# A change to a kernel

A Trainium2 kernel in raw Bass. Each change is traced through the code before it is run; then its result is given, and at the end why.

## The inputs

From the reference program:

~~~python
D_MODEL = 1024
BATCH = 1
SEQ = 256
DEPTH = 1
DEC_BATCH = 8
DEC_SEQ = 4
PAST_LEN = 2048
PAGE_SIZE = 128
D_MIX = D_MODEL
W_RWKV = D_MIX // 2
N_R = 64
H_R = W_RWKV // N_R
LORA_W = D_MODEL // 16
LORA_A = D_MODEL // 16
LORA_G = D_MODEL // 8
R_PROJ = 3 * W_RWKV + LORA_W + LORA_A + LORA_G
GN_EPS = 64e-5
W_GDN = D_MIX - W_RWKV
D_G = 128
H_G = W_GDN // D_G
GDN_CONV_DIM = 3 * W_GDN
CONV_W = 4
G_PROJ = GDN_CONV_DIM + W_GDN + 2 * H_G
P_TOT = R_PROJ + G_PROJ
GDN_CHUNK = 64
N_MEM = 256
H_X = 4
D_X = D_MODEL // H_X
N_EXPERTS = 32
TOP_K = 4
D_FF = D_MODEL
SWIGLU_LIMIT = 7.0
SWIGLU_ALPHA = 1.702
MOE_BLOCK = 128
RMS_EPS = 1e-6
kernel_name = 'hymba_rwkv7_gdn_memx_moe_step'
F32 = jnp.float32
~~~

The reference program's inputs, by name, type and shape:

~~~text
x_prompt: float32 [1, 256, 1024]
x_sample: float32 [8, 4, 1024]
mem_prompt: float32 [1, 256, 1024]
state_rwkv: float32 [1, 8, 8, 64, 64]
state_rwkv_shift: float32 [1, 8, 1792]
state_gdn: float32 [1, 8, 4, 128, 128]
state_gdn_conv: float32 [1, 8, 3, 1536]
cache_mem_k: float32 [1, 8, 256, 4, 256]
cache_mem_v: float32 [1, 8, 256, 4, 256]
norm_mix: float32 [1, 1024]
w_in: float32 [1, 1024, 3848]
mu_shift: float32 [1, 1792]
w0: float32 [1, 512]
w2_decay: float32 [1, 64, 512]
a0: float32 [1, 512]
a2_iclr: float32 [1, 64, 512]
g2_gate: float32 [1, 128, 512]
k_k: float32 [1, 512]
k_a: float32 [1, 512]
r_k: float32 [1, 8, 64]
lnx_w: float32 [1, 512]
lnx_b: float32 [1, 512]
conv_w: float32 [1, 4, 1536]
a_log: float32 [1, 4]
dt_bias: float32 [1, 4]
gdn_norm_w: float32 [1, 128]
w_out: float32 [1, 1024, 1024]
norm_cross: float32 [1, 1024]
norm_mem: float32 [1, 1024]
wq_x: float32 [1, 1024, 1024]
wk_x: float32 [1, 1024, 1024]
wv_x: float32 [1, 1024, 1024]
wo_x: float32 [1, 1024, 1024]
norm_ffn: float32 [1, 1024]
router_w: float32 [1, 1024, 32]
router_b: float32 [1, 32]
w1_e: float32 [1, 32, 1024, 2048]
b1_e: float32 [1, 32, 2048]
w2_e: float32 [1, 32, 1024, 1024]
b2_e: float32 [1, 32, 1024]
final_norm: float32 [1024]
~~~

## The kernel

This version passes the check below. Parts that the changes do not touch are left out, as marked.

~~~python
from contextlib import ExitStack
import concourse.bass as bass
from concourse import mybir
F32 = mybir.dt.float32
I32 = mybir.dt.int32
ALU = mybir.AluOpType
ACT = mybir.ActivationFunctionType
AXX = mybir.AxisListType.X
P = 128
D = 1024
KC = D // P
TP, NB, TS = 256, 8, 4
NS = NB * TS
T = TP + NS
TILES = [(0, P), (P, P), (TP, NS)]
HR, NR = 8, 64
HG, DG = 4, 128
PAIRS = HR * NR // P
# ... lines 19 to 25 left out
CR = 64
NCR = TP // CR
RW = 1 + TP + NB * (1 + TS)
GW = CW - 1 + TP + NB * (CW - 1 + TS)
NM = 256
# ... lines 31 to 40 left out
        self.sem, self.n = sem, 0
# ... lines 42 to 67 left out
        ps = outer.enter_context(nc.psum_tensor("ps", [P, 8, 512], F32))
        ident = sb(outer, "ident", [P, P])
# ... lines 70 to 85 left out
        sem = semaphores(self.nc, self.outer, "ah")
# ... lines 87 to 133 left out
def mix_heads(nc, a, out, ahead, sb, ps, ident, ones, x, g8, eps, m, st):
# ... lines 135 to 150 left out
    m.plast = sb(st, "plast", [P, PAIRS, NCR + NB])
    m.be = sb(st, "be", [P, NCR * PAIRS, CR])
    m.ka = sb(st, "ka", [P, NCR * PAIRS, CR])
    m.ar = sb(st, "ar", [P, NCR * PAIRS, 2, CR])
# ... lines 155 to 157 left out
    m.v_c = sb(st, "v_c", [P, 18, NR])
    m.xm = sb(st, "xm", [P, R_TILES, T])
    m.qk = m.xm[:, 0:8, :].rearrange("p (j h) t -> p j h t", j=2)
# ... lines 161 to 187 left out
WC = CW - 1 + TP + NB * (CW - 1 + TS)
# ... lines 189 to 191 left out
        self.kind, self.i, self.group, self.at, self.n = kind, i, group, at, n
# ... lines 193 to 196 left out
        at = 0
# ... lines 198 to 209 left out
def front(nc, a, out, sb, ps, ident, ones, x, g8, eps, m):
    with ExitStack() as st:
        sem = semaphores(nc, st, "in")
        lvl, tri, tr64, tr4, stri, head64, blk4, bm4 = m.lvl, m.tri, m.tr64, m.tr4, m.stri, m.head64, m.blk4, m.bm4
        vec, sc, xm = m.vec, m.sc, m.xm
# ... lines 215 to 218 left out
        vrow = sb(st, "vrow", [V_ROWS, P])
        rc = sb(st, "rc", [P, R_PROJ + CONV])
        row = rc[0:1 + NB, 0:R_PROJ]
        prev, cvr, shr = rc[0:NS, 0:R_PROJ], rc[0:NB * NJ, 0:CONV], rc[NB * NJ:NS, 0:R_PROJ]
        h_tm = m.kvb[:, 0:3 * D].rearrange("p (i d) -> p i d", i=3)
        memx = rc[:, 0:2 * D].rearrange("p (i d) -> p i d", i=2)
        junk = m.hTm[:, :, :].rearrange("p c n -> p (c n)").rearrange("p (i n) -> p i n", i=2)
        stat = m.stat
        sprev = sb(st, "sprev", [P, R_TILES, NB])
        cprev = sb(st, "cprev", [P, C_TILES, NB * NJ])
        last = sb(st, "last", [P, R_TILES, 1 + NB])
        lastc = sb(st, "lastc", [P, C_TILES, (1 + NB) * NJ])
        ba = sb(st, "ba", [P, T])
        w2x = sb(st, "w2x", [65, HR * NR])
        a2 = sb(st, "a2", [P, HR * NR])
        g2 = sb(st, "g2", [P, HR * NR])
        dtb = sb(st, "dtb", [P, 2, HG])
        x_in = [sem(f"x_in{i}") for i in range(3)]
        vec_in, mix_in, small_in, tail_in = sem("vec_in"), sem("mix_in"), sem("small_in"), sem("tail_in")
        x_sq, x_root, x_h, x_turned, cleared = (sem(n) for n in ("x_sq", "x_root", "x_h", "x_turned", "cleared"))
        x_kept_by = [sem("x_kept_v"), sem("x_kept_a")]
        x_chain = Count(sem("x_chain"))
        w_in = [sem(f"w_in{i}") for i in range(NG)]
        masks = Count(sem("masks"))
        cols, seq = pieces()
        w_view = a["w_in"][0].rearrange("(p c) n -> p c n", c=KC)
        def load_w(eng, g):
            c0, n = cols[g]
            eng.dma_start(wst[g % NG][:, :, 0:n], w_view[:, :, c0:c0 + n]).then_inc(w_in[g % NG], 16)
        pr = sb(st, "pr", [P, 4, RW])
        pg = sb(st, "pg", [P, 4, GW])
        dif = sb(st, "dif", [P, 2, RW - 1])
        thx = sb(st, "thx", [65, T])
        sg = sb(st, "sg", [P, T])
        wl = sb(st, "wl", [P, 3, HR * NR])
        rkc = sb(st, "rkc", [P, PAIRS])
        v_s = sb(st, "v_s", [P, 2, 2, 2 * NS])
        cwh = sb(st, "cwh", [P, 48])
        gm = sb(st, "gm", [P, HG * NB])
        nrm = sb(st, "nrm", [P, 2, WC])
        once = sb(st, "once", [P, NS])
        first = sb(st, "first", [P, 2, P])
        rw3 = sb(st, "rw3", [P, 3 * PAIRS * T])
        pc, px, pi, av, kk, tmp = (part[:, j * PAIRS * T:(j + 1) * PAIRS * T].rearrange("p (q t) -> p q t", q=PAIRS)
                                   for part in (m.kvb, rw3) for j in range(3))
        cv = m.kvb[:, 0:C_TILES * WC].rearrange("p (i w) -> p i w", i=C_TILES)
# ... lines 265 to 270 stand in the diff
            return ap.rearrange(axis, b=NB)
        prj, ev, pads, mixed, convd = (sem(n) for n in ("prj", "ev", "pads", "mixed", "convd"))
        turned, turned_ok = sem("turned"), sem("turned_ok")
        th_ready, z_done, z_t, wl_ready = (sem(n) for n in ("th", "z", "z_t", "wl"))
        a_done, a_t, sq_ready, ss_done, root, sg_t = (sem(n) for n in ("a", "a_t", "sq", "ss", "root", "sg_t"))
        g_done, gate_ok, cs_done, p_ready, kk_done, k_ok = (sem(n) for n in ("g", "gate", "cs", "p", "kk", "k"))
        rkk, bonus, bonus_used, ka_ok = (sem(n) for n in ("rkk", "bonus", "bonus_used", "ka_ok"))
        v_turned, v_kept, v_spread = sem("v_turned"), sem("v_kept"), sem("v_spread")
        rows_t, moved, stored = sem("rows_t"), sem("moved"), sem("stored")
        bt, x_ok, ex, ln, gs, gc, gm_ok, egc = (sem(n) for n in ("bt", "x", "ex", "ln", "gs", "gc", "gm", "egc"))
        th_v, sq, sqd, gss, groot, inv_ok, spread, n_ok, zth = (
            sem(n) for n in ("th_v", "gsq", "sqd", "gss", "groot", "inv_ok", "spread", "n_ok", "zth"))
        mem_in, mem_sq, mem_root, mem_h, mem_t, mem_ok = (
            sem(f"mem_{n}") for n in ("in", "sq", "root", "h", "turned", "ok"))
        d, z = Count(sem("dve_chain")), Count(sem("zeroed"))
        with nc.Block() as block:
            @block.sync
            def _(sp):
                xp = a["x_prompt"][0].rearrange("(i p) d -> i p d", p=P)
                for i in range(2):
                    sp.dma_start(x[:, i, :], xp[i]).then_inc(x_in[i], 16)
                sp.dma_start(x[:NS, 2, :], a["x_sample"].rearrange("b t d -> (b t) d")).then_inc(x_in[2], 16)
                load_w(sp, 0)
                sp.dma_start(g8[:, 0, :], a["norm_mix"][0].rearrange("(p c) -> p c", c=KC)).then_inc(mix_in, 16)
                rows = [("mu_shift", V_MU, 14), ("a0", V_A0, 4), ("k_k", V_KK, 4), ("k_a", V_KA, 4),
                        ("r_k", V_RK, 4), ("lnx_w", V_LW, 4), ("lnx_b", V_LB, 4), ("conv_w", V_CW, 48),
                        ("gdn_norm_w", V_GN, 1)]
                for name, r0, n in rows:
                    src = a[name][0]
                    src = (src.rearrange("h n -> (h n)") if name == "r_k" else
                           src.rearrange("w n -> (w n)") if name == "conv_w" else src)
                    sp.dma_start(vrow[r0:r0 + n, :], src.rearrange("(r p) -> r p", p=P)).then_inc(vec_in, 16)
                sp.dma_start(cvr, a["state_gdn_conv"][0].rearrange("b j n -> (b j) n")).then_inc(vec_in, 16)
                sp.wait_ge(cleared, 1)
                sp.dma_start(shr, a["state_rwkv_shift"][0]).then_inc(vec_in, 16)
                load_w(sp, 1)
                for i, n in ((1, "norm_cross"), (2, "norm_mem"), (3, "norm_ffn")):
                    sp.dma_start(g8[:, i, :], a[n][0].rearrange("(p c) -> p c", c=KC)).then_inc(small_in, 16)
                load_w(sp, 2)
                sp.dma_start(w2x[0:64, :], a["w2_decay"][0]).then_inc(tail_in, 16)
                sp.dma_start(w2x[64:65, :], a["w0"]).then_inc(tail_in, 16)
                sp.dma_start(a2[64:P, :], a["a2_iclr"][0]).then_inc(tail_in, 16)
                sp.dma_start(g2[:, :], a["g2_gate"][0]).then_inc(tail_in, 16)
                sp.dma_start(dtb[:, 0, :], a["dt_bias"][0].partition_broadcast(P)).then_inc(tail_in, 16)
                sp.dma_start(dtb[:, 1, :], a["a_log"][0].partition_broadcast(P)).then_inc(tail_in, 16)
                sp.wait_ge(turned, 2)
                sp.dma_start(memx, a["mem_prompt"][0].rearrange("(i p) d -> p i d", p=P)).then_inc(mem_in, 16)
# ... lines 318 to 323 stand in the diff
                sp.wait_ge(prj, 1 + max(t for t, q in enumerate(seq) if q.group == 13))
                for p in range(PAIRS):
                    for h in range(2):
                        sp.dma_start(m.stage_c[NR * h:NR * h + NR, p],
                                     a["state_rwkv"][0, :, 2 * p + h].rearrange("b v k -> v b k")).then_inc(m.stage_in, 16)
                sp.wait_ge(prj, 1 + max(t for t, q in enumerate(seq) if q.group == 14))
                m.kv.load(sp, 0)
                sp.wait_ge(stored, 32)
            @block.gpsimd
            def _(pool):
                def keep(ap, pattern, base, cm):
                    masks.step(pool, nc.gpsimd.affine_select(ap, ap, pattern, ALU.is_ge, 0.0, base, cm))
                masks.step(pool, nc.gpsimd.memset(eps[:, 0:1], RMS_EPS))
                masks.step(pool, nc.gpsimd.memset(eps[:, 1:2], GN_EPS))
                masks.step(pool, nc.gpsimd.memset(ident[:], 1.0))
                masks.step(pool, nc.gpsimd.affine_select(ident[:], ident[:], [[-1, P]], ALU.is_equal, 0.0, 0, 1))
                nc.gpsimd.memset(rc[0:NS, CONV:R_PROJ], 0.0).then_inc(cleared, 1)
                nc.gpsimd.memset(pr[:, :, 0:1], 0.0).then_inc(pads, 1)
                pool.wait_ge(pads, 1)
                nc.gpsimd.memset(pg[:, :, 0:NJ], 0.0).then_inc(pads, 1)
                pool.wait_ge(pads, 2)
                nc.gpsimd.memset(thx[64:65, :], 1.0).then_inc(pads, 1)
                pool.wait_ge(pads, 3)
                for ap in (ones[:], blk4[:], tri[:], stri[:], tr64[:, :, :], tr4[:, :, :], bm4[:, :, :]):
                    masks.step(pool, nc.gpsimd.memset(ap, 1.0))
                for ap in (lvl[:, :, :], head64[:]):
                    masks.step(pool, nc.gpsimd.memset(ap, 0.0))
                keep(tri[:], [[1, P]], 0, -1)
                keep(stri[:], [[1, P]], -1, -1)
                for mk in (tr64, tr4):
                    keep(mk[:, 0, :], [[1, P]], -1, -1)
                    keep(mk[:, 1, :], [[1, P]], 0, -1)
                keep(tr64[:, :, 64:], [[0, 2], [0, 64]], -64, 1)
                for j in range(2):
                    v = tr4[:, j, :].rearrange("p (b t) -> p b t", t=TS)
                    keep(v, [[-TS, P // TS], [0, TS]], 0, 1)
                v = blk4[:].rearrange("p (b t) -> p b t", t=TS)
                keep(v, [[-TS, P // TS], [0, TS]], 0, 1)
                keep(v, [[TS, P // TS], [0, TS]], TS - 1, -1)
                keep(bm4[:, :, :], [[-32, 4], [-4, NB]], 0, 1)
                keep(bm4[:, :, :], [[32, 4], [4, NB]], 3, -1)
                for j in range(2):
                    masks.step(pool, nc.gpsimd.memset(head64[64 * j:64 * j + 64, 64 * j:64 * j + 64], 1.0))
                for lv in range(7):
                    B = 1 << lv
                    v = lvl[:, lv, :].rearrange("p (j h b) -> p j h b", h=2, b=B)[:, :, 1, :]
# ... lines 370 to 375 left out
                pool.wait_ge(p_ready, 3 * 4 + 3)
                pool.wait_ge(k_ok, 1)
                nc.gpsimd.tensor_tensor(m.ka[:, :, :].rearrange("r (c p) t -> r p c t", p=PAIRS),
                                        xk[:, :, 0:TP].rearrange("r p (c t) -> r p c t", t=CR),
                                        pi[:, :, 0:TP].rearrange("r p (c t) -> r p c t", t=CR), ALU.mult).then_inc(ka_ok, 1)
# ... lines 381 to 386 left out
            def _(pe):
# ... lines 388 to 431 left out
                def rate():
                    pe.wait_ge(turned_ok, 3)
                    for p in pairs:
                        if p == 3:
                            pe.wait_ge(z_t, 1)
                        nc.tensor.matmul(ps[:, p, 0:T], a2[64:P, p * P:(p + 1) * P], xm[64:P, 12, :], start=True,
                                         stop=True).then_inc(a_done, 1)
                def key_squares():
                    pe.wait_ge(masks.sem, masks.n)
                    pe.wait_ge(sq_ready, 1)
                    for p, b in enumerate((4, 5, 0, 1)):
                        pe.wait_ge(*((z_t, 3) if p < 2 else (a_t, p - 1)))
                        nc.tensor.matmul(ps[:, b, 0:T], head64[:], tmp[:, p, :], start=True, stop=True).then_inc(ss_done, 1)
                def gates():
                    pe.wait_ge(sg_t, 1)
                    for p in pairs:
                        pe.wait_ge(*((a_t, p + 3) if p < 2 else (root, p - 1)))
                        nc.tensor.matmul(ps[:, 2 + p, 0:T], g2[:, p * P:(p + 1) * P], sg[:, :], start=True,
                                         stop=True).then_inc(g_done, 1)
                def decay_sums():
                    pe.wait_ge(wl_ready, 3)
                    pe.wait_ge(root, 4)
                    for p in pairs:
                        if p >= 2:
                            pe.wait_ge(gate_ok, p - 1)
                        for i in range(2):
                            ins = nc.tensor.matmul(ps[:, p, 256 * i:256 * i + 256], wl[:, i, p * P:(p + 1) * P],
                                                   tr64[:, :, :], start=True, stop=True)
                        ins.then_inc(cs_done, 1)
                    pe.wait_ge(gate_ok, 3)
                    for p in pairs:
                        ins = nc.tensor.matmul(ps[:, 4, 64 * p:64 * p + 64], wl[:NS, 2, p * P:(p + 1) * P],
                                               tr4[:NS, :, 0:NS], start=True, stop=True)
                    ins.then_inc(cs_done, 1)
                def bonuses():
                    for p, b in enumerate((5, 0, 1, 2)):
                        pe.wait_ge(*((p_ready, 3 * p) if p else (gate_ok, 4)))
                        pe.wait_ge(rkk, p + 1)
                        nc.tensor.matmul(ps[:, b, 0:T], head64[:], tmp[:, p, :], start=True, stop=True).then_inc(bonus, 1)
                def turn_ba():
                    pe.wait_ge(ev, 15)
                    pe.wait_ge(p_ready, 12)
                    for i in range(2):
                        nc.tensor.matmul(ps[:, 3, 8 * i:8 * i + 8], ba[:, P * i:P * i + P], once[:, 0:8], start=True, stop=True)
                    for h in range(HG):
# ... lines 477 to 493 stand in the diff
                    for p in pairs:
                        r = slice(64 * (p % 2), 64 * (p % 2) + 64)
                        ins = nc.tensor.matmul(ps[r, 0, (p // 2) * P:(p // 2) * P + P], v_s[:, p // 2, p % 2, :], ident[:],
                                               start=True, stop=True)
                    ins.then_inc(v_turned, 1)
                def gate_sums():
                    pe.wait_ge(gs, 1)
                    nc.tensor.matmul(ps[:, 3, 0:8], tri[:], sc[:, S_G, 0:8], start=True, stop=True)
                    nc.tensor.matmul(ps[:, 3, 8:9], tr4[:, 1, :], sc[:, S_G, 8:9], start=True, stop=True)
                    nc.tensor.matmul(ps[:, 3, 16:24], ones[:], sc[:, S_G, 0:8], start=True, stop=True)
                    nc.tensor.matmul(ps[:, 3, 24:25], blk4[:], sc[:, S_G, 8:9], start=True, stop=True)
                    nc.tensor.matmul(ps[:, 3, 32:64], ones[:], gm[:, :], start=True, stop=True).then_inc(gc, 1)
                def turn_rows():
                    pe.wait_ge(ev, 14)
                    pe.wait_ge(mem_ok, 2)
                    pe.wait_ge(v_kept, 2)
                    for i in range(R_TILES):
                        ins = nc.tensor.transpose(ps[:1 + NB, (1, 2, 4, 5)[i // 4], P * (i % 4):P * (i % 4) + P],
                                                  last[:, i, :], ident[:])
                    ins.then_inc(rows_t, 1)
                def turn_memory(half):
                    pe.wait_ge(mem_h, 2)
                    pe.wait_ge(*((bonus_used, 4), (mem_ok, 1))[half])
                    for c in range(4 * half, 4 * half + 4):
                        for i in range(2):
                            at = NM * (c % 2) + P * i
                            ins = nc.tensor.transpose(ps[:, 1 + c % 4 // 2, at:at + P], memx[:, i, c::KC], ident[:])
                    ins.then_inc(mem_t, 1)
                def norms(g, b):
                    pe.wait_ge(*((v_kept, 3), (moved, 1))[g])
                    pe.wait_ge(sqd, g + 1)
                    for i in range(HG):
                        ins = nc.tensor.matmul(ps[NS * i:NS * i + NS, b, 0:WV], ones[:, 0:NS], th[g][:, i, 0:WV],
                                               start=True, stop=True, tile_position=(0, NS * i))
                    ins.then_inc(gss, 1)
                def spread_norms(g):
                    pe.wait_ge(inv_ok, g + 1)
                    pe.wait_ge(*((moved, 1), (n_ok, 1))[g])
                    pe.wait_ge(gm_ok, 1)
                    for i in range(HG):
                        r = slice(NS * i, NS * i + NS)
                        ins = nc.tensor.matmul(ps[:, 1 + i, 0:WV], first[r, g, :], nrm[r, g, 0:WV], start=True, stop=True,
                                               tile_position=(NS * i, 0))
                    ins.then_inc(spread, 1)
                def turn_conv_rows():
                    pe.wait_ge(ev, 27)
                    pe.wait_ge(n_ok, 2)
                    for i in range(C_TILES):
                        ins = nc.tensor.transpose(
                            ps[:(1 + NB) * NJ, 1 + i // 4, P * (i % 4):P * (i % 4) + P], lastc[:, i, :], ident[:])
                        if i % 4 == 3:
                            ins.then_inc(rows_t, 1)
                pe.wait_ge(masks.sem, 4)
                idle_products(14)
                turn_x()
                for t in range(len(seq)):
                    project(t)
                    if t == 0:
                        turn_inputs()
                    elif t == 3:
                        decay()
                    elif t == 5:
                        rate()
                    elif t == 7:
                        key_squares()
                    elif t == 9:
                        gates()
                    elif t == 11:
                        decay_sums()
                    elif t == 14:
# ... lines 564 to 571 stand in the diff
                    elif t == 18:
                        gate_sums()
                    elif t == 19:
                        turn_memory(1)
                    elif t == 21:
                        turn_rows()
                    elif t == 23:
                        norms(0, 0)
                    elif t == 26:
                        spread_norms(0)
                        norms(1, 5)
                    elif t == 29:
                        spread_norms(1)
                turn_conv_rows()
            @block.scalar
            def _(act):
                def empty(t):
                    q, b = seq[t], 6 + t % 2
                    act.wait_ge(prj, t + 1)
                    src = ps[:q.n, b, 0:T]
                    if q.kind == "r":
                        if t >= 4:
                            act.wait_ge(mixed, t - 3)
                        v = samples(pr[:, t % 4, 1 + TP:])
                        nc.scalar.copy(pr[:, t % 4, 1:1 + TP], src[:, 0:TP])
                        nc.scalar.copy(v[:, :, 1:], samples(src[:, TP:]))
                        nc.scalar.copy(v[:, :, 0], sprev[:, q.i, :])
                        nc.scalar.copy(last[:, q.i, :], src[:, TP - 1::TS]).then_inc(ev, 1)
                    elif q.kind == "ba":
                        nc.scalar.copy(ba[:, :], ps[:, b, 0:T]).then_inc(ev, 1)
                    elif q.kind == "c":
                        if t >= 19:
                            act.wait_ge(convd, (t - 19) // 2 + 1)
                        s = (t - 15) % 4
                        v = samples(pg[:, s, NJ + TP:])
                        nc.scalar.copy(pg[:, s, NJ:NJ + TP], src[:, 0:TP])
                        nc.scalar.copy(v[:, :, NJ:], samples(src[:, TP:]))
                        nc.scalar.copy(v[:, :, 0:NJ], samples(cprev[:, q.i, :]))
                        nc.scalar.copy(lastc[:, q.i, :].rearrange("p (k j) -> p k j", j=NJ),
                                       src[:, TP - TS:].rearrange("p (k u) -> p k u", u=TS)[:, :, 1:]).then_inc(ev, 1)
                    else:
                        nc.scalar.activation(m.zt[:, q.i, :], src, ACT.Copy, scale=0.5).then_inc(ev, 1)
                def exps(p):
                    act.wait_ge(kk_done, 1)
                    act.wait_ge(cs_done, p + 1)
                    v = ps[:, p, :].rearrange("p (i j t) -> p i j t", i=2, j=2)
                    for dst, j, s in ((px, 0, 1.0), (pc, 1, 1.0), (pi, 1, -1.0)):
                        nc.scalar.activation(dst[:, p, 0:TP].rearrange("p (i t) -> p i t", i=2), v[:, :, j, :],
                                             ACT.Exp, scale=s).then_inc(p_ready, 1)
# ... lines 621 to 635 left out
                for t in range(len(seq)):
                    empty(t)
                    if t == 2:
                        act.wait_ge(mixed, 2)
# ... lines 640 to 650 left out
                    elif t == 6:
                        act.wait_ge(sq_ready, 1)
                        for p in pairs:
# ... lines 654 to 664 left out
                    elif t == 10:
                        for p in pairs:
# ... lines 667 to 671 left out
                    elif t == 14:
                        act.wait_ge(cs_done, 5)
                        v = ps[:, 4, 0:256].rearrange("p (q j t) -> p q j t", q=4, j=2)
                        for dst, j, s in ((px, 0, 1.0), (pc, 1, 1.0), (pi, 1, -1.0)):
                            nc.scalar.activation(dst[:, :, TP:], v[:, :, j, :], ACT.Exp, scale=s).then_inc(p_ready, 1)
                        act.wait_ge(mixed, 14)
                        act.wait_ge(z.sem, 4)
                        for h in range(2):
                            r = slice(64 * h, 64 * h + 64)
                            ins = nc.scalar.copy(v_s[r, :, :, NS * h:NS * h + NS],
                                                 xv[r, :, TP:].rearrange("p (i j) t -> p i j t", i=2))
# ... lines 683 to 708 left out
                    elif t == 22:
# ... lines 710 to 715 left out
                        ins.then_inc(moved, 1)
# ... lines 717 to 739 left out
                ins.then_inc(moved, 1)
            @block.vector
            def _(dve):
                def mix(t):
                    i, s = seq[t].i, t % 4
                    dve.wait_ge(ev, t + 1)
                    d.step(dve, nc.vector.tensor_tensor(dif[:, t % 2, :], pr[:, s, 0:RW - 1], pr[:, s, 1:], ALU.subtract))
                    mu = vec[:, V_MU + i:V_MU + i + 1]
                    nc.vector.scalar_tensor_tensor(xm[:, i, 0:TP], dif[:, t % 2, 0:TP], mu, pr[:, s, 1:1 + TP],
                                                   ALU.mult, ALU.add)
                    nc.vector.scalar_tensor_tensor(samples(xm[:, i, TP:]), samples(dif[:, t % 2, TP:])[:, :, 1:], mu,
                                                   samples(pr[:, s, 1 + TP:])[:, :, 1:], ALU.mult, ALU.add).then_inc(mixed, 1)
# ... lines 752 to 770 left out
                def two(src):
                    return src[:, :, 0:TP], src[:, :, TP + NJ:].rearrange("p h (b u) -> p h b u", b=NB)[:, :, :, 0:TS]
                def normalise(g, dst, tiles):
                    dve.wait_ge(spread, g + 1)
                    src, by = two(cv[:, tiles, :]), two(ps[:, 1:5, 0:WC])
                    to = dst[:, :, 0:TP], dst[:, :, TP:].rearrange("p h (b u) -> p h b u", b=NB)
                    for j in range(2):
                        ins = nc.vector.tensor_tensor(to[j], src[j], by[j], ALU.mult)
                    ins.then_inc(n_ok, 1)
                def products(which):
                    for name, j, f0, f1 in which:
                        big = {"ar": m.ar[:, :, j, :], "be": m.be[:, :, :]}[name]
                        v0, v1 = (f[:, :, 0:TP].rearrange("r p (c t) -> r p c t", t=CR) for f in (f0, f1))
# ... lines 784 to 821 left out
                for t in range(2, 6):
                    mix(t)
                    p = t - 2
                    dve.wait_ge(mixed, t + 1)
# ... lines 826 to 843 left out
                for p in pairs:
                    ins = nc.vector.tensor_scalar(tmp[:, p, :], av[:, p, :], 1.0, vec[:, V_KA + p:V_KA + p + 1],
                                                  ALU.subtract, ALU.mult)
                d.step(dve, ins)
                mix(9)
                dve.wait_ge(kk_done, 1)
                d.step(dve, nc.vector.scalar_tensor_tensor(xk, tmp[:, :, :], 1.0, xk, ALU.add, ALU.mult))
                for p in pairs:
                    nc.vector.scalar_tensor_tensor(tmp[:, p, :], xr[:, p, :], vec[:, V_RK + p:V_RK + p + 1],
                                                   xk[:, p, :], ALU.mult, ALU.mult).then_inc(rkk, 1)
                nc.vector.tensor_tensor(av[:, :, :], kk[:, :, :], av[:, :, :], ALU.mult).then_inc(k_ok, 1)
                for t in range(10, 14):
                    mix(t)
                    if t < 12:
                        i = t - 10
                        dve.wait_ge(mem_root, i + 1)
                        d.step(dve, nc.vector.reciprocal(stat[:, i, 2:3], stat[:, i, 1:2]))
                        nc.vector.tensor_scalar(memx[:, i, :], memx[:, i, :], stat[:, i, 2:3], None,
                                                ALU.mult).then_inc(mem_h, 1)
                dve.wait_ge(masks.sem, masks.n)
                nc.vector.tensor_reduce(m.bmask[:], bm4[:, :, :].rearrange("p m b -> p b m"), AXX, ALU.add)
                for h in range(2):
                    r = slice(NR * h, NR * h + NR)
                    nc.vector.tensor_copy(m.lv64[r, :, :], lvl[r, 0:6, r])
                    nc.vector.tensor_copy(m.tr64h[r, :, :], tr64[r, :, r])
                    nc.vector.tensor_copy(m.id64[r, :], ident[r, r])
                dve.wait_ge(k_ok, 1)
                dve.wait_ge(p_ready, 3 * 4 + 3)
                dve.wait_ge(z.sem, 4)
                products((("ar", 0, px, kk), ("be", 0, av, pi), ("ar", 1, pc, xr)))
                nc.vector.tensor_copy(m.plast[:, :, 0:NCR], pc[:, :, CR - 1:TP:CR])
                nc.vector.tensor_copy(m.plast[:, :, NCR:], pc[:, :, TP + TS - 1::TS])
                dve.wait_ge(mixed, 14)
                for p, b in enumerate((5, 0, 1, 2)):
                    dve.wait_ge(bonus, p + 1)
                    nc.vector.tensor_tensor(m.bv[:, p, :], ps[:, b, 0:T], xv[:, p, :], ALU.mult).then_inc(bonus_used, 1)
                dve.wait_ge(bt, 1)
                for j, rw in ((0, S_BE), (1, S_X)):
                    nc.vector.tensor_copy(sc[:, rw, 0:8].rearrange("p (i h) -> p i h", i=2),
                                          ps[:, 3, 0:16].rearrange("p (i j h) -> p i j h", i=2, j=2)[:, :, j, :])
                    for h in range(HG):
                        r = slice(NS * h, NS * h + NS)
                        ins = nc.vector.tensor_copy(sc[r, rw, 8:9], ps[r, 3, 16 + 4 * j + h:17 + 4 * j + h])
                d.step(dve, ins)
                d.step(dve, nc.vector.tensor_tensor(sc[:, S_X, :], sc[:, S_X, :], sc[:, S_DT, :], ALU.add))
                d.step(dve, nc.vector.tensor_scalar(sc[:, S_Y, :], sc[:, S_X, :], -1.0, None, ALU.mult))
# ... lines 890 to 899 stand in the diff
                nc.vector.tensor_scalar(sc[:, S_BE, :], sc[:, S_BE, :], 0.5, 0.5, ALU.mult, ALU.add)
                d.step(dve, nc.vector.scalar_tensor_tensor(sc[:, S_G, :], sc[:, S_X, :], -1.0, sc[:, S_AL, :],
# ... lines 902 to 908 stand in the diff
                        "p (i v) -> p i v", i=2)[:, :, NR * h:NR * h + NR])
                ins.then_inc(v_kept, 1)
                convolve(1)
                dve.wait_ge(gc, 1)
                nc.vector.tensor_copy(sc[:, S_GC, :], ps[:, 3, 0:9])
                nc.vector.tensor_copy(m.glb[:, :], ps[:, 3, 32:64])
                d.step(dve, nc.vector.tensor_copy(sc[:, S_GL, :], ps[:, 3, 16:25]))
                nc.vector.tensor_tensor(sc[:, S_KT, :], sc[:, S_GL, :], sc[:, S_GC, :], ALU.subtract).then_inc(gm_ok, 1)
                convolve(2)
                silu(0, k_t)
                convolve(3)
                dve.wait_ge(egc, 2)
                nc.vector.tensor_scalar(sc[:, S_NEG, :], sc[:, S_EG, :], -1.0, None, ALU.mult)
                silu(1, q_t)
                convolve(4)
                dve.wait_ge(groot, 1)
                nc.vector.reciprocal(nrm[:, 0, 0:WV], nrm[:, 0, 0:WV]).then_inc(inv_ok, 1)
                convolve(5)
                normalise(0, m.qk[:, 0], k_t)
                dve.wait_ge(groot, 2)
                nc.vector.reciprocal(nrm[:, 1, 0:WV], nrm[:, 1, 0:WV]).then_inc(inv_ok, 1)
                dve.wait_ge(th_v, 3)
                nc.vector.scalar_tensor_tensor(m.gv[:, :, 0:TP], th[0][:, :, 0:TP], 1.0, cv[:, v_t, 0:TP], ALU.add,
                                               ALU.mult)
                for h in range(HG):
                    by, src = (samples(ap[:, TP + NJ:])[:, :, 0:TS] for ap in (th[0][:, h, :], cv[:, 8 + h, :]))
                    nc.vector.scalar_tensor_tensor(samples(m.gv[:, h, TP:]), by, 1.0, src, ALU.add, ALU.mult)
                normalise(1, m.qk[:, 1], q_t)
                for k, tiles in enumerate((slice(0, 3), slice(3, 4))):
                    dve.wait_ge(zth, k + 1)
                    nc.vector.scalar_tensor_tensor(m.zt[:, tiles, :], thz[:, tiles], 1.0, m.zt[:, tiles, :], ALU.add,
                                                   ALU.mult)
def over(ap, n, at=1):
    v = ap.unsqueeze(at)
    shape = list(v.shape)
    shape[at] = n
    return v.broadcast_to(shape)
class Inversion:
    def __init__(self, nc, ps, ident, m, sem, flats, own, mb, gmx, tinv, tinvg):
        NGR, U, LV = 3, 8, 6
        low, high = slice(0, NR), slice(NR, P)
        ct, tt, xt = [flats[4], flats[5], own[0]], own[1:4], flats[0:3]
        ct, tt, xt, (gd, tg) = ([v.rearrange("p (u t) -> p u t", u=U) for v in w] for w in (ct, tt, xt, own[4:6]))
        at = [mb[:, 0:U, 0, :], mb[:, U:2 * U, 0, :], gd]
        tr = [tinv[:, 0:U, :], tinv[:, U:2 * U, :], tg]
        gd_ok, cut, init, c_ok, tg_ok = sem("gd"), sem("cut"), sem("init"), sem("c_ok"), sem("tg_ok")
        t_ok = [sem(f"t_ok{g}") for g in range(NGR)]
        x_done, x_ok = [sem(f"x_done{g}") for g in range(NGR)], [sem(f"x_ok{g}") for g in range(NGR)]
        z_done, z_ok = [sem(f"z_done{g}") for g in range(NGR)], [sem(f"z_ok{g}") for g in range(NGR)]
        n_done, n_ok, p_done, p_ok, q_done = (sem(n) for n in ("n_done", "n_ok", "p_done", "p_ok", "q_done"))
        row = (2, 0, 1)
        steps = [(lv, g) for lv in range(1, LV) for g in row]
        order = [(kind, lv, g) for lv in range(1, LV) for kind in "XZ" for g in row]
        emptied = {"X": x_ok, "Z": z_ok}
        bank = {q: (i + 7) % 8 for i, q in enumerate(order)}
        n_bank, p_bank, q_bank = (bank[q] for q in (("X", LV - 1, 2), ("Z", LV - 2, 1), ("Z", LV - 2, 0)))
        def blocks(ap):
            return ap.rearrange("p (u t) -> p u t", u=U)
        def out_of(q):
            return blocks(ps[:, bank[q], :])
        def begin_cuts(pool, mb_ok, rows_done):
            for k, (lv, g) in enumerate(steps):
                if lv > 1:
# ... lines 972 to 1059 left out
class MemoryKV:
    NW = 2
    def __init__(self, nc, a, a_out, w, sem, ident, ps, hTm, kT, vtm):
        self.nc, self.ident, self.ps, self.hTm, self.kT, self.vtm = nc, ident, ps, hTm, kT, vtm
# ... lines 1064 to 1069 left out
        self.src = [a[n][0].rearrange("(p c) n -> p c n", c=KC) for n in ("wk_x", "wv_x")]
# ... lines 1071 to 1073 left out
    def load(self, sp, n):
# ... lines 1075 to 1077 left out
        sp.dma_start(self.w[:, n % self.NW], self.src[n // HX][:, :, DX * (n % HX):DX * (n % HX) + DX]).then_inc(
# ... lines 1079 to 1112 left out
def sample_step(nc, a, out, sb, ps, ident, ones, m):
    with ExitStack() as st:
        sem = semaphores(nc, st, "sa")
# ... lines 1116 to 1139 left out
        vc = m.v_c[:, 16:18, :]
# ... lines 1141 to 1152 left out
        with nc.Block() as block:
# ... lines 1154 to 1303 left out
            def _(dve):
                nc.vector.tensor_copy(gvs[:, :].rearrange("p (h t) -> p h t", h=HG), m.gv[:, :, TP:])
                nc.vector.tensor_copy(ks_c[:, :, :].rearrange("p j (h t) -> p j h t", h=HG),
                                      m.qk[:, :, :, TP:]).then_inc(ks_ok, 1)
# ... lines 1308 to 1332 left out
                for ap, src in ((arm[0], m.ar_s[:, 0].rearrange("p j q t -> p (j q t)")),
                                (arm[1], m.ar_s[:, 1].rearrange("p j q t -> p (j q t)")),
                                (ksm, ks_c[:, :, :].rearrange("p j t -> p (j t)"))):
                    nc.vector.tensor_copy(
                        ap.rearrange("p (b s) -> p b s", s=260)[:, :, 0:256].rearrange(
                            "p b (c u) -> p b c u", u=NS)[:, :, :, 0:TS],
                        src.rearrange("p (c b t) -> p b c t", c=8, b=NB)).then_inc(picked, 1)
# ... lines 1340 to 1377 left out
                nc.vector.tensor_tensor(mst[:, :, :, :], mst[:, :, :, :], over(m.plast[:, :, NCR:], NR, 3),
# ... lines 1379 to 1416 left out
def prompt_chunks(nc, out, sb, ps, ident, ones, m):
    with ExitStack() as st:
        sem = semaphores(nc, st, "pc")
        NU, NG = NCR * PAIRS, 2 * HG
# ... lines 1421 to 1426 left out
        tinv = sst_flat[:, 0:NU * CR].rearrange("p (u t) -> p u t", u=NU)
        tinvg = sst_flat[:, NU * CR:NU * CR + NG * P].rearrange("p (u t) -> p u t", u=NG)
# ... lines 1429 to 1439 left out
        order = ([("kt", 0), ("kt", 1), ("vt", 0), ("vt", 1)] + [("mb", c) for c in range(2)]
                 + [("row", 0), ("row", 1)] + [("gm", i, h) for i in range(2) for h in range(2)]
                 + [("mb", c) for c in range(2, NCR)] + [("mk", c) for c in range(NCR)]
# ... lines 1443 to 1456 left out
        def products(pe):
            for i, q in enumerate(order):
# ... lines 1459 to 1470 left out
                elif q[0] in ("kt", "vt"):
                    src = m.qk[:, 0] if q[0] == "kt" else m.gv
                    for h in range(HG):
                        ins = nc.tensor.transpose(ps[:, b, P * h:P * h + P], src[:, h, P * q[1]:P * q[1] + P],
# ... lines 1475 to 1481 left out
                elif q[0] == "gm":
                    t = slice(P * q[1], P * q[1] + P)
                    for j in range(2):
                        h = 2 * q[2] + j
                        ins = nc.tensor.matmul(ps[:, b, 256 * j:256 * j + 256].rearrange(
                            "p (j t) -> p j t", j=2), m.qk[:, 0, h, t], m.qk[:, :, h, t], start=True, stop=True)
# ... lines 1488 to 1588 left out
        def scan_r(c):
            u0 = PAIRS * c
            each_head(lambda p: ([(ps[:, 0, cols[p]], m.ar[:, u0 + p, 0, :], ms[:, c % 2, p, :])] if c else []) + [
                (ps[:, 0, cols[p]], mk[:, u0 + p, 0, :], m.v_c[:, u0 + p, :])], r_done)
# ... lines 1593 to 1595 left out
        def scan_w(pe, i):
            if i:
                pe.wait_ge(r0_ok, 1)
            src = r0 if i else vt
            each(lambda h: [(ps[:, 6, P * h:P * h + P], tinvg[:, 4 * i + h, :], src[:, h, :])], w_done)
        def scan_my(pe, c):
# ... lines 1602 to 1605 left out
            each_head(lambda p: [(ps[:, 3, cols[p]], ka_tm[:, u0 + p, :], m.v_c[:, u0 + p, :]),
                                 (ps[:, 3, cols[p]], be_tm[:, u0 + p, :], un[:, p, :])], m_done)
            each_head(lambda p: ([(ps[:, 2, cols[p]], m.ar[:, u0 + p, 1, :], ms[:, c % 2, p, :])] if c else []) + [
                (ps[:, 2, cols[p]], mk[:, u0 + p, 1, :], m.v_c[:, u0 + p, :]),
# ... lines 1610 to 1622 left out
        with nc.Block() as block:
# ... lines 1624 to 1636 left out
            def _(pe):
# ... lines 1638 to 1648 left out
                for c in range(1, NCR):
# ... lines 1650 to 1652 left out
                    if c == 2:
                        pe.wait_ge(s_ok, 1)
                        for j, b in ((0, 4), (1, 5)):
                            for h in range(HG):
                                ins = nc.tensor.matmul(ps[:, b, P * h:P * h + P], m.qk[:, j, h, P:2 * P], ss[:, h, :],
# ... lines 1658 to 1673 left out
                pe.wait_ge(m_ok, NCR)
                for p in range(PAIRS):
                    for r in heads:
                        ins = nc.tensor.matmul(ps[r, 5, NR * p:NR * p + NR], ms[r, NCR % 2, p, :], ident[r, r],
# ... lines 1678 to 1680 left out
            def _(act):
# ... lines 1682 to 1685 left out
                for c in range(NCR):
# ... lines 1687 to 1700 left out
            def _(dve):
# ... lines 1702 to 1705 left out
                for c in range(NCR):
# ... lines 1707 to 1742 left out
def read_out(nc, out, sb, ps, ident, eps, m, ahead):
    with ExitStack() as st:
        sem = semaphores(nc, st, "ro")
# ... lines 1746 to 1754 left out
        with nc.Block() as block:
# ... lines 1756 to 1781 left out
            def _(dve):
# ... lines 1783 to 1804 left out
                def scaled(r, p, cols, src):
                    return nc.vector.tensor_scalar(yT[r, p, cols], src, m.vec[r, V_LW + p:V_LW + p + 1],
# ... lines 1807 to 1828 left out
            def _(pe):
# ... lines 1830 to 1832 left out
                for p in range(PAIRS):
                    for c in range(NCR):
                        for h in range(2):
                            r = slice(64 * h, 64 * h + 64)
                            ins = nc.tensor.matmul(ps[r, p, CR * c:CR * c + CR], y[r, PAIRS * c + p, :], ident[r, r],
# ... lines 1838 to 1849 left out
def attention(nc, a, out, ahead, sb, ps, ident, ones, x, g8, stat, eps, m):
    with ExitStack() as st:
        sem = semaphores(nc, st, "at")
        oT = ahead.oT = sb(ahead.outer, "oT", [P, KC, T])
        with ExitStack() as s0:
# ... lines 1855 to 1864 left out
            with ExitStack() as s1:
# ... lines 1866 to 1877 left out
                with nc.Block() as block:
# ... lines 1879 to 1980 left out
                    def _(dve):
# ... lines 1982 to 1986 left out
                        def keep(i, cs, done):
                            t0, n = TILES[i]
                            dve.wait_ge(turned[i], cs)
                            src = ps[:, 7, 0:NS * cs] if i == 2 else ps[:, 2 * i, 0:n * cs]
                            nc.vector.tensor_tensor(hT[:, 0:cs, t0:t0 + n], src.rearrange("p (c t) -> p c t", c=cs),
# ... lines 1992 to 2009 left out
def attend(nc, sb, ps, ident, qT, kT, v, oT, rstd, hT, qm, cache):
    with ExitStack() as st:
        sem = semaphores(nc, st, "ax")
        pr = sb(st, "probs", [P, 8, NM])
# ... lines 2014 to 2027 left out
        with nc.Block() as block:
# ... lines 2029 to 2040 left out
            def _(pe):
# ... lines 2042 to 2080 left out
                for h in range(HX):
                    pe.wait_ge(n_ok, h + 1)
                    for mt in range(2):
                        for i in range(2):
                            ins = nc.tensor.transpose(ps[:, h, NM * mt + P * i:NM * mt + P * i + P],
                                                      pr[:, 2 * h + i, P * mt:P * mt + P], ident[:])
# ... lines 2087 to 2126 left out
            def _(dve):
# ... lines 2128 to 2134 left out
                def divide(h):
                    dve.wait_ge(e_ok, 2 * h + 2)
                    ch.step(dve, nc.vector.reciprocal(mx[:, 2, 2 * h:2 * h + 2], mx[:, 1, 2 * h:2 * h + 2]))
                    nc.vector.tensor_tensor(pr[:, 2 * h:2 * h + 2, :], pr[:, 2 * h:2 * h + 2, :],
# ... lines 2139 to 2178 left out
            def _(act):
                def power(h):
                    act.wait_ge(mx_ok, h + 1)
                    for u in (2 * h, 2 * h + 1):
                        nc.scalar.activation(pr[:, u, :], ps[:, h, NM * (u % 2):NM * (u % 2) + NM], ACT.Exp,
# ... lines 2184 to 2204 left out
        sem = semaphores(nc, st, "ca")
# ... lines 2206 to 2230 left out
def experts(nc, a, out, ahead, sb, ps, ident, ones, x, g8, stat, eps):
    with ExitStack() as st:
        sem = semaphores(nc, st, "mo")
# ... lines 2234 to 2338 left out
        with ExitStack() as rt:
# ... lines 2340 to 2381 left out
            with nc.Block() as block:
# ... lines 2383 to 2743 left out
                def _(act):
                    def root(i, src, bias):
                        nc.scalar.activation(rstd[:, i:i + 1], src, ACT.Sqrt, bias=bias, scale=1.0 / D).then_inc(root_ok, 1)
# ... lines 2747 to 2842 left out
                def _(dve):
# ... lines 2844 to 2904 left out
                    def logit(i, src):
                        return nc.vector.scalar_tensor_tensor(lg[:, i, :], src, rstd[:, i:i + 1], rb, ALU.mult, ALU.add)
# ... lines 2907 to 3060 left out
    arrays, ins, outs = {}, {}, []
# ... lines 3062 to 3064 left out
        ins[name] = nc.dram_tensor(f"in_{name}_dram", arr.shape, _mybir.dt.from_np(arr.dtype),
                                   kind="ExternalInput").ap()
# ... lines 3067 to 3071 left out
~~~

## The check

Each version is built for the chip and then run in the instruction-level simulator with its race detector on. The run must end, and the outputs must be finite and agree with the reference within bounds. A version can fail by a data race, a semaphore race, a deadlock, NaN or inf, wrong values, a read of memory that it has not written, or a refusal by the build. The simulator fills memory that was never written with NaN and refuses most reads of bytes that still belong to an earlier tile.

## Change 1, to the kernel above

~~~diff
--- before.py
+++ after.py
@@ -265,6 +265,8 @@
         th = [rw3[:, j * HG * WC:(j + 1) * HG * WC].rearrange("p (i w) -> p i w", i=HG) for j in range(2)]
         thz = rw3[:, HG * WC:HG * WC + HG * T].rearrange("p (i t) -> p i t", i=HG)
         xr, xk, xv = (xm[:, 4 * j:4 * j + 4, :] for j in range(3))
+        v_sw = m.qk[:, 1].rearrange("p h t -> p (h t)")[:, 0:PAIRS * TP].rearrange("p (c q d) -> p c q d", c=NCR, q=PAIRS)
+        vs_in = sem("vs_in")
         pairs = range(PAIRS)
         q_t, k_t, v_t = slice(0, 4), slice(4, 8), slice(8, 12)
         def samples(ap, axis="p (b u) -> p b u"):
@@ -318,6 +320,16 @@
                 for g in range(NG, len(cols)):
                     sp.wait_ge(prj, 1 + max(t for t, q in enumerate(seq) if q.group == g - NG))
                     load_w(sp, g)
+                    if g == 10:
+                        sp.wait_ge(mixed, 14)
+                        for p in pairs:
+                            for h in range(2):
+                                for i in range(2):
+                                    for j in range(2):
+                                        to, at = (slice(NR * h + NS * q, NR * h + NS * q + NS) for q in (j, i))
+                                        sp.dma_start(v_sw[to, :, p, NS * i:NS * i + NS],
+                                                     xv[at, p, 0:TP].rearrange("p (c j t) -> p j c t", c=NCR, j=2)[:, j]
+                                                     ).then_inc(vs_in, 16)
                 sp.wait_ge(moved, 1)
                 sp.dma_start(out[3][0], row[0:1, :]).then_inc(stored, 16)
                 sp.dma_start(out[9][0], row[1:1 + NB, :]).then_inc(stored, 16)
@@ -477,17 +489,6 @@
                         ins = nc.tensor.matmul(ps[NS * h:NS * h + NS, 3, 16:24], ba[:, TP:T], once[:, 0:8],
                                                start=True, stop=True, tile_position=(0, NS * h))
                     ins.then_inc(bt, 1)
-                def turn_v():
-                    pe.wait_ge(mixed, 14)
-                    for half in range(2):
-                        pe.wait_ge(*((p_ready, 15), (bonus_used, 1))[half])
-                        for u in range(8 * half, 8 * half + 8):
-                            c, p = u // PAIRS, u % PAIRS
-                            for h in range(2):
-                                r = slice(64 * h, 64 * h + 64)
-                                ins = nc.tensor.matmul(ps[r, 4 + half, NR * (u % 8):NR * (u % 8) + NR],
-                                                       xv[r, p, c * CR:c * CR + CR], ident[r, r], start=True, stop=True)
-                        ins.then_inc(v_turned, 1)
                 def turn_sample_v():
                     pe.wait_ge(v_spread, 1)
                     pe.wait_ge(bonus_used, 2)
@@ -564,8 +565,6 @@
                         bonuses()
                     elif t == 15:
                         turn_ba()
-                    elif t == 16:
-                        turn_v()
                     elif t == 17:
                         turn_sample_v()
                         turn_memory(0)
@@ -890,10 +889,10 @@
                 nc.vector.tensor_tensor(sc[:, S_Y, :], sc[:, S_X, :], sc[:, S_Y, :], ALU.max).then_inc(x_ok, 1)
                 dve.wait_ge(ka_ok, 3)
                 convolve(0)
+                dve.wait_ge(vs_in, 16 * 8 * PAIRS)
                 for half in range(2):
-                    dve.wait_ge(v_turned, half + 1)
-                    nc.vector.tensor_copy(m.v_c[:, 8 * half:8 * half + 8, :].rearrange("p u v -> p (u v)"),
-                                          ps[:, 4 + half, :]).then_inc(v_kept, 1)
+                    nc.vector.transpose(m.v_c[:, 8 * half:8 * half + 8, :].rearrange("p u v -> p (u v)"),
+                                        v_sw[:, 2 * half:2 * half + 2].rearrange("p c q d -> p (c q d)")).then_inc(v_kept, 1)
                 dve.wait_ge(ln, 1)
                 d.step(dve, nc.vector.tensor_scalar(sc[:, S_X, :], sc[:, S_X, :], 0.0, None, ALU.max))
                 d.step(dve, nc.vector.tensor_tensor(sc[:, S_X, :], sc[:, S_X, :], sc[:, S_U, :], ALU.add))
@@ -902,7 +901,7 @@
                                                            ALU.mult, ALU.mult))
                 nc.vector.tensor_scalar(gm[:, :], bm4[:, :, :].rearrange("p m b -> p (m b)"), sc[:, S_G, 8:9], None,
                                         ALU.mult).then_inc(gs, 1)
-                dve.wait_ge(v_turned, 3)
+                dve.wait_ge(v_turned, 1)
                 for q in range(4):
                     r, h = slice(NS * q, NS * q + NS), q % 2
                     ins = nc.vector.tensor_copy(m.v_c[r, 16:18, :], ps[r, 0, 0:256].rearrange(
~~~

### Trace

1. Hunks in order.
 - Names: `v_sw`, a view of the first `PAIRS * TP` = 4*256 = 1024 elements per partition of `m.qk[:, 1]`, shaped [128, c=4, q=4, d=64], and a new semaphore `vs_in`.
 - SP queue: in the `load_w` loop, at `g == 10`, a wait on `mixed` 14 and 4*2*2*2 = 32 DMAs from `xv` to `v_sw`, each adding 16 to `vs_in`.
 - PE: `turn_v` goes, with its waits `(mixed, 14)`, `(p_ready, 15)` and `(bonus_used, 1)`, its writes to banks 4 and 5, and two increments of `v_turned`.
 - PE dispatch: the `t == 16` call goes.
 - DVE: two PSUM copies into `m.v_c` become two `nc.vector.transpose` reads of `v_sw` after `vs_in` >= 512.
 - DVE: the sample wait `v_turned` 3 becomes 1.

2. Semaphore totals. There are 32 DMAs at 16 each, so 512, and `16 * 8 * PAIRS` = 512. The wait takes the full sum, so no partial completion of one DMA can satisfy it in place of another. `v_turned` now has one increment, in `turn_sample_v`, and one wait for 1. `v_kept` still reaches 2 from the halves and then 3, so `turn_rows` (2) and `norms` (3) can be met. The counts agree.

3. Do the values come out right? Take h=0, p=0, i=1, j=0: `to` = partitions 0..31, `at` = 32..63. The destination columns are 32..63 of each c, and the source columns are 64c+0..31. In general, `v_sw[64h+32j+a, c, p, 32i+t]` = `xv[64h+32i+a, p, 64c+32j+t]`. The Trainium skill's VectorE page says that the transpose works on independent 32×32 blocks. Each block turned in its place gives `v_c[64h+32j+t, 4c+p, 32i+a]` = `xv[64h+32i+a, p, 64c+32j+t]`, which is the token-by-value layout that `turn_v` made with `ident`. The last trip (h=1, i=1, j=1, p=3) gives partitions 96..127 and columns 32..63, in range. Half 0 covers c=0,1, which is u 0..7; half 1 covers u 8..15. Both sides are [128, 512] fp32 in SBUF. The arithmetic is right.

4. Whose bytes are `v_sw`? `m.qk = m.xm[:, 0:8, :].rearrange("p (j h) t -> p j h t", j=2)`, so `m.qk[:, 1]` is `xm` tiles 4 to 7. `xr, xk, xv = (xm[:, 4 * j:4 * j + 4, :] ...)`, so `xk` is also `xm` tiles 4 to 7. `v_sw` therefore lies on `xk`: with T = 288, 1024 elements are all of tiles 4, 5, 6 and columns 0..159 of tile 7. `xv` is tiles 8 to 11, so the DMAs' source and destination are disjoint. The question becomes who still reads `xk` when the DMAs write.

5. Readers of `xk`. DVE rewrites it (`xk, tmp[:, :, :], 1.0, xk`), reads it for `rkk`, and issues `k_ok` before `for t in range(10, 14): mix(t)`. The `mixed` 14 increment comes from a later mix, so those DVE uses come earlier on that queue. The other reader is Pool:
 `pool.wait_ge(p_ready, 3 * 4 + 3)`, `pool.wait_ge(k_ok, 1)`, then `tensor_tensor(m.ka..., xk[:, :, 0:TP]..., pi..., ALU.mult).then_inc(ka_ok, 1)`.
 This reads columns 0..255 of all four `xk` tiles and overlaps `v_sw` heavily.

6. What orders the SP writes behind that read? The SP queue holds no wait on `ka_ok`. Its waits before the DMAs are `prj` and `mixed` 14. SP loads groups 0, 1 and 2 before a loop starting at `NG`, so NG is 3 and `g == 10` waits for the projections of group 7. `pieces` is left out, so the group's exact tiles are not printed. The kinds in `empty` show 14 `r` tiles (t 0..13), `ba` at 14 and `c` from 15. At 256 columns a group the 1792 `r` columns would fill groups 0..6, making group 7 the `ba` piece or the first `c` pair, hence a wait near `prj` 15 to 17.

7. Could `prj` 17 imply the Pool read? On PE, `project(16)` follows `turn_ba` at t == 15, whose waits are `ev` 15 and `p_ready` 12. `bonuses` at t == 14 needs at most `p_ready` 9 and `rkk`. The last three `p_ready` increments come from ACT inside `elif t == 14`, after `empty(14)` has raised `ev` to 15. PE can therefore finish t = 15 and 16 while ACT has not given `p_ready` 13, 14, 15. Pool cannot even start `ka` until 15. The body of `project` is not shown; with banks `6 + t % 2` its natural need at t = 16 is `ev` 15, which does not cover `ka`, and no printed wait of PE names `ka_ok`.

8. Does `mixed` 14 help? DVE raises it at mix(13), before its own `dve.wait_ge(p_ready, 3 * 4 + 3)`. ACT at t == 14 waits for `mixed` 14 only after issuing the three exps, and this wait gives SP nothing. So `mixed` 14 can stand before `p_ready` 15. It orders the source `xv`, not the destination.

9. Could a later group wait save it? Even if group 7 reached t = 17 or 18, `prj` would show at most that ACT passed t == 14's exps. It would not show that Pool finished `ka`: DVE's `dve.wait_ge(ka_ok, 3)` stands before `convolve(0)`, and `convd` enters only at `empty(19)`. A Pool multiply over 1024 elements is still unordered against the DMAs. The removed `turn_v` never wrote `xk`, so it needed no such order; the new destination does.

10. Remaining places. DVE passes `ka_ok` 3 before `vs_in`, but that orders only what DVE issues after it, not the DMA writes. `normalise(1, m.qk[:, 1], q_t)` follows the transposes on the DVE queue after many instructions and semaphore waits. Bank 5, no longer written by `turn_v`, is next used under `v_kept` waits. No cycle appears: SP's `mixed` 14 depends on nothing that SP loads later.

11. Weighing: layout, counts and the PSUM waits hold. The fault is the DMA write into `v_sw`, aliasing `xk`, while Pool's `ka` multiply may still be reading or not yet begun. If the write lands first, `ka` would also take wrong values, but the detector should report the unordered pair before any comparison of outputs. The forecast is a data race between the SP DMAs and the GpSimd read of `xk`; the only doubt is the unseen text of `project` and `pieces`.

Verdict before the run: it fails with a data race (chance of passing: 6 in 100).

### Result

The version failed with a data race.

~~~text
RaceCondition: Single-core race (core 0)
READ(xm) without proper synchronization with prior op WRITE(xm) that updates in_vs_in to 16, but this READ only waited on in_vs_in >= 0. The prior op is SDMA packets on HWDGE queue of SP (qSPDynamicHW) engines 0,1,2,3,4,5,6,7,8,9,10,11,12,13,14,15 (#36 on engine 0).
Prior Instruction I-99 :  SP DMACopy wait:S[in_mixed]>=14 out=[dt.float32@xm_set+1152:[[4032, 32], [256, 4], [1, 32]]] in=[dt.float32@xm_set+2304:[[4032, 32], [64, 4], [1, 32]]] queue=qSPDynamicHW mode=Copy oob_is_err=True cce_op=AluOpType.bypass single_packet=False ant_dge_precooked=False  update:S[in_vs_in]+=16
Current Instruction I-273 :  PL TensorTensor wait:S[in_k]>=1 out=[dt.float32@ka_set:[[1024, 128], [64, 4], [256, 4], [1, 64]]] in=[dt.float32@xm_set+1152:[[4032, 128], [288, 4], [1, 256]], dt.float32@kvb_set+2304:[[4128, 128], [288, 4], [1, 256]]] op=AluOpType.mult  update:S[in_ka_ok]++1
~~~

## Trying a fix

Steps 4 to 6 found this: I-99 is the DMA writing `v_sw` at xm offset 1152, I-273 Pool's `ka` product reading `xk` there, awaiting `in_k` only. Before the DMAs, SP must wait for `ka_ok` 3, the count DVE takes; Pool's left-out products likely complete it.

~~~diff
--- before.py
+++ after.py
@@ -323,4 +323,5 @@
                     if g == 10:
                         sp.wait_ge(mixed, 14)
+                        sp.wait_ge(ka_ok, 3)
                         for p in pairs:
                             for h in range(2):
~~~

Every DMA into `v_sw` now follows Pool's `ka` read, and `mixed` 14 still covers the source `xv`. Waiting for 3 likely includes the sample columns. A deadlock is unlikely: group 10 is already issued, and `ka_ok` needs nothing printed that SP loads later. The remaining risks are a left-out reader of `xk` and the fp32 block transpose, which the first failure may have hidden; a pass is the likelier outcome. Chance of passing: 80 in 100.

The patched version passed the check.

The pass confirms that waiting for `ka_ok` 3 removes the reported race and that the transposed layout gives accepted outputs; it was not run on a chip. The patch cures the fault and gives up the overlap of the DMAs, and of later SP loads, with Pool's multiply. "awaiting `in_k` only" is false: Pool first runs `pool.wait_ge(p_ready, 3 * 4 + 3)`. "must wait for `ka_ok` 3" is too strong: another buffer would also serve. That all three counts of `ka_ok` come from Pool's products is a guess about left-out lines.

## Why change 1 failed

The rule: a DMA that reuses bytes must be ordered after their last reader; a wait that covers the DMA's source does not by itself do this. Here `v_sw` lies on `xk`, which Pool's `ka` product reads, and the message names that write and that read.

In the first kernel the Pool read was safe: the later printed write of `m.qk[:, 1]`, `normalise(1, ...)`, follows `dve.wait_ge(ka_ok, 3)`.

A chip would be exposed too, not run: the code leaves queue and engine unordered, and `ka` could be computed from values of `xv`.

The trace in hindsight. The forecast was right. Steps 4 to 6 decided it, and they hold on the alias, the Pool reader and the missing `ka_ok` wait. The message shows the write first, as step 11 allowed. Step 6's list of SP waits leaves out `cleared` 1 and `turned` 2, and step 9's "at most" is too strong for t = 18, where PE has also passed `bonus_used` 4; none of these orders the write behind the `ka` read. Step 7 leaves out `gate_ok` 4, for which `bonuses` also waits. The end of step 8 is too broad: by step 5, `mixed` 14 also puts the DVE uses of `xk` before the DMAs; it leaves out the Pool read. Recounted: 32 DMAs × 16 = 512; 3 × 288 = 864, so 160 columns of tile 7; `bonuses` needs at most `p_ready` 9; the `convd` wait starts at t = 19. Steps 6, 7 and 9 rested on the left-out `pieces` and `project`; the result settles their open doubt, since no unseen line orders the DMA with the multiply. The failing run stopped before it could judge the layout of step 3; the patched version keeps that layout and passed.

To carry over. When a change places a DMA staging buffer on a view of an existing tensor, resolve the view to its base tensor and list every engine that still reads or writes those bytes, and find what orders each before the DMA; a wait that protects the DMA's source does not by itself order its destination.
